# A change to a kernel

A Trainium2 kernel in raw Bass. Each change is traced through the code before it is run; then its result is given, and at the end why.

## The inputs

From the reference program:

~~~python
D_MODEL = 4096
BATCH = 1
SEQ = 256
DEPTH = 1
HEAD_DIM = 128
Q_BLOCK = 128
SUPER_LEN = 1024
ROPE_THETA = 10000.0
NORM_EPS = 1e-6
SB_HEADS = 4
DSA_HEADS = 4
DSA_KV_HEADS = 1
DSA_IDX_HEADS = 4
DSA_IDX_DIM = 64
DSA_TOPK = 256
NSA_HEADS = 4
NSA_KV_HEADS = 1
NSA_CMP_LEN = 32
NSA_CMP_STRIDE = 16
NSA_SLC_LEN = 32
NSA_N_SEL = 8
NSA_WINDOW = 512
NSA_FORCED_SCORE = 1e4
DIL_PATTERNS = ((128, 1), (512, 4), (2048, 16))
DIL_GROUPS = len(DIL_PATTERNS)
DIL_HEADS_PER_GROUP = 2
DIL_MAX_WINDOW = max(w for w, _ in DIL_PATTERNS)
N_BRANCHES = 4
GATE_RANK = 256
PEER_HEADS = 8
PEER_N_KEYS = 64
PEER_EXPERTS = PEER_N_KEYS ** 2
PEER_KEY_DIM = 128
PEER_TOPK = 16
SB_W = SB_HEADS * HEAD_DIM
DSA_Q_W = DSA_HEADS * HEAD_DIM
DSA_KV_W = DSA_KV_HEADS * HEAD_DIM
DSA_IQ_W = DSA_IDX_HEADS * DSA_IDX_DIM
NSA_Q_W = NSA_HEADS * HEAD_DIM
NSA_KV_W = NSA_KV_HEADS * HEAD_DIM
DIL_Q_W = DIL_GROUPS * DIL_HEADS_PER_GROUP * HEAD_DIM
DIL_KV_W = DIL_HEADS_PER_GROUP * HEAD_DIM
def setup_inputs(seed: int = 0) -> dict:
    key = jax.random.key(seed)
    ks = jax.random.split(key, 16)
    def nrm(k, shape, scale):
        return jax.random.normal(k, shape, jnp.float32) * scale
    return {
        'x': nrm(ks[0], (BATCH, SEQ, D_MODEL), 1.0),
        'norm_mix': 1.0 + nrm(ks[1], (DEPTH, D_MODEL), 0.02),
        'w_in': nrm(ks[2], (DEPTH, D_MODEL, IN_WIDTH), D_MODEL ** -0.5),
        'qk_gain': 1.0 + nrm(ks[3], (DEPTH, N_QK_GAINS, HEAD_DIM), 0.02),
        'nsa_pe': nrm(ks[4], (DEPTH, 2, NSA_CMP_LEN, HEAD_DIM), 0.1),
        'nsa_w1': nrm(ks[5], (DEPTH, 2, NSA_CMP_LEN, HEAD_DIM, HEAD_DIM), (NSA_CMP_LEN * HEAD_DIM) ** -0.5),
        'nsa_w2': nrm(ks[6], (DEPTH, 2, HEAD_DIM, HEAD_DIM), HEAD_DIM ** -0.5),
        'gate_down': nrm(ks[7], (DEPTH, D_MODEL, GATE_RANK), D_MODEL ** -0.5),
        'gate_up': nrm(ks[8], (DEPTH, N_BRANCHES, GATE_RANK, D_MODEL), GATE_RANK ** -0.5),
        'w_branch': nrm(ks[9], (DEPTH, BRANCH_WIDTH, D_MODEL), SB_W ** -0.5),
        'w_out': nrm(ks[10], (DEPTH, D_MODEL, D_MODEL), D_MODEL ** -0.5),
        'norm_ffn': 1.0 + nrm(ks[11], (DEPTH, D_MODEL), 0.02),
        'peer_wq': nrm(ks[12], (DEPTH, D_MODEL, PEER_HEADS * PEER_KEY_DIM), D_MODEL ** -0.5),
        'peer_subkeys': nrm(ks[13], (DEPTH, PEER_HEADS, 2, PEER_N_KEYS, PEER_KEY_DIM // 2), (PEER_KEY_DIM // 2) ** -0.5),
        'peer_u': nrm(ks[14], (DEPTH, PEER_EXPERTS, D_MODEL), D_MODEL ** -0.5),
        'peer_v': nrm(ks[15], (DEPTH, PEER_EXPERTS, D_MODEL), (PEER_HEADS * PEER_TOPK) ** -0.5),
    }
def setup_inputs(seed=0):
    import zlib
    import numpy as np
    out = dict(_drawn_inputs(seed))
    spreads = {}
    factors = {'norm_mix': 3.2, 'qk_gain': 8.0, 'nsa_pe': 3.708, 'norm_ffn': 23.199}
    for name, (base, spread) in spreads.items():
        noise = np.random.default_rng([zlib.crc32(name.encode()), seed]).standard_normal(out[name].shape)
        drawn = base * np.exp(spread * noise) if base else spread * noise
        out[name] = __import__('jax').numpy.asarray(drawn.astype(out[name].dtype))
    for name, factor in factors.items():
        out[name] = (out[name] * factor).astype(out[name].dtype)
    return out
~~~

## The kernel

This version passes the check below. Parts that the changes do not touch are left out, as marked.

~~~python
import numpy as np
import concourse.bass as bass
from concourse import mybir
F32 = mybir.dt.float32
F32R = mybir.dt.float32r
BF16 = mybir.dt.bfloat16
U32 = mybir.dt.uint32
ALU = mybir.AluOpType
ACT = mybir.ActivationFunctionType
AX = mybir.AxisListType.X
P = 128
S = 256
NT = S // P
D = 4096
# ... lines 15 to 32 left out
def in_cols(g):
    return slice(max(FIRST + 512 * (g - 1), 0), FIRST + 512 * g)
def in_width(g):
    return 512 if g else FIRST
HEADS = {
# ... lines 38 to 42 left out
RING = 4
LEAD = RING - 1
CPG = KT // 2
GRP = D // 512
# ... lines 47 to 50 left out
for _b in MERGE:
    MIX_CH[_b] = _c
    _c += GRP * (1 + MIX_K[_b] // 2)
CH_OUT = _c
CH_WQ = CH_OUT + GRP * CPG
CH_U = CH_WQ + 2 * CPG
CH_V = CH_U + GRP * CPG
CH_END = CH_V + GRP * CPG
GN_MIX = NG1
GN_OUT = GN_MIX + 2 * 4 * GRP
GN_WQ = GN_OUT + GRP
GN_U = GN_WQ + 2
GN_V = GN_U + GRP
CH_F = CH_V + 2 * CPG
PAIRS = GRP // 2
FAST = (0, 2, 4, 6, 8, 10)
# ... lines 67 to 69 left out
KB = 1024
# ... lines 71 to 76 left out
TURNS = [(52, 0, "i", (0,)), (53, 1, "i", (1,)), (54, 2, "i", (2,)),
# ... lines 78 to 81 left out
Z_TURN = 152
# ... lines 83 to 129 left out
def build(nc, io):
# ... lines 131 to 146 left out
    w_hi = at("w_hi", [P, RING, 1024], F32R, RG0 + 4 * RING * KB)
    w_lo = at("w_lo", [P, RING, 1024], F32R, RG0 + 8 * RING * KB)
# ... lines 149 to 166 left out
    def over(name, shape, col):
        first = PJ0 + col * 4 // 512 * 512
        second = PJ0 + (row + col * 4 + (0 if col else 511)) // 512 * 512
        return at(name + "_hi", shape, F32R, first), at(name + "_lo", shape, F32R, second)
# ... lines 171 to 252 left out
    h_rows = at("h_rows", [P, NT, D], F32, PJ0)
# ... lines 254 to 272 left out
    acc = nc.alloc_psum_tensor("acc", [P, 2, NT, 512], F32)
    side = nc.alloc_psum_tensor("side", [P, 4, 512], F32)
    def sems(*names):
        return [nc.alloc_semaphore(n) for n in names]
    raw_loaded = sems(*(f"raw_loaded{i}" for i in range(RING)))
    hi_ready, lo_ready, chunk_used = sems("hi_ready", "lo_ready", "chunk_used")
# ... lines 279 to 284 left out
    x_loaded = sems(*(f"x_loaded{n}" for n in range(GRP)))
    cmp_loaded = {n: nc.alloc_semaphore("cmp_loaded_" + n) for n in "abcd"}
    cmp_p1, cmp_r1, cmp_p2, cmp_split, cmp_summed = sems("cmp_p1", "cmp_r1", "cmp_p2", "cmp_split", "cmp_summed")
    stick_loaded, subkeys_loaded, iotas_loaded, stored = sems(
        "stick_loaded", "subkeys_loaded", "iotas_loaded", "stored")
    xt_hi_done, xt_lo_done = sems("xt_hi_done", "xt_lo_done")
    squares_done, rstd_ready, half_ready = sems("squares_done", "rstd_ready", "half_ready")
    head_ms_done, head_rstd_done, heads_ready = sems("head_ms_done", "head_rstd_done", "heads_ready")
    turned, turned_copied = sems("turned", "turned_copied")
    z_turned, z_hi_done, z_lo_done = sems("z_turned", "z_hi_done", "z_lo_done")
    index_ready, index_read, nsa_gate_ready = sems("index_ready", "index_read", "nsa_gate_ready")
    scores_ready, row_max_ready, exp_ready = sems("scores_ready", "row_max_ready", "exp_ready")
    probs_ready, probs_turned, probs_copied = sems("probs_ready", "probs_turned", "probs_copied")
    pv_done, out_hi_done, out_lo_done = sems("pv_done", "out_hi_done", "out_lo_done")
    cmp_blocks, cmp_hidden, cmp_act, cmp_out = sems("cmp_blocks", "cmp_hidden", "cmp_act", "cmp_out")
    cmp_square, cmp_rstd, cmp_normed, cmp_turned, cmp_ready = sems(
        "cmp_square", "cmp_rstd", "cmp_normed", "cmp_turned", "cmp_ready")
    stick_scores, stick_soft, stick_masked = sems("stick_scores", "stick_soft", "stick_masked")
    stick_sums, stick_arg, stick_exp, stick_weights = sems("stick_sums", "stick_arg", "stick_exp", "stick_weights")
    stick_out, stick_hi, stick_lo = sems("stick_out", "stick_hi", "stick_lo")
    gate_used, pq_turned, pq_copied = sems("gate_used", "pq_turned", "pq_copied")
    key_scores, picks_shifted, picks_exp = sems("key_scores", "picks_shifted", "picks_exp")
    picks_ready, picks_turned, picks_copied = sems("picks_ready", "picks_turned", "picks_copied")
    act_copied, = sems("act_copied")
    act_blocked, act_stored, act_moved = sems("act_blocked", "act_stored", "act_moved")
    mix_blocked, = sems("mix_blocked")
    mix_stored, mix_moved = sems("mix_stored0", "mix_stored1"), sems("mix_moved0", "mix_moved1")
    row_copied, row_blocked, row_stored, row_moved = sems("row_copied", "row_blocked", "row_stored", "row_moved")
    branch_half, term_half = sems("branch_half", "term_half")
# ... lines 314 to 319 stand in the diff
    wmat_ready, wmat_hi, wmat_lo = sems("wmat_ready", "wmat_hi", "wmat_lo")
    dve_chain, act_chain, pool_chain = sems("dve_chain", "act_chain", "pool_chain")
    def chain(eng, own):
        count = [0]
        def then(instruction):
            count[0] += 1
            instruction.then_inc(own, 1)
            eng.wait_ge(own, count[0])
        return then
    def put_part(n, g):
        return side[:, n % 2, :].rearrange("p (t g q) -> p g q t", g=2, q=32)[:, g]
    def pair_bank(i):
        return (GN_V + i) % 2
    def tile_rows(h):
        return slice(h * P, (h + 1) * P)
    def flat(ap):
        return ap.rearrange("p a b -> p (a b)")
    def by_block(tile):
        return tile.rearrange("p (h a j) -> p h a j", h=NT, a=4)
    def h_tile(k):
        if k < NX2:
            return x2_hi[:, k, :], x2_lo[:, k, :]
        return x3_hi[:, k - NX2, :], x3_lo[:, k - NX2, :]
    def row_part(q, j):
        return row_t[:, :, q % 2, j].rearrange("p a h j -> p h a j")
    def cmp_sums(w):
# ... lines 346 to 350 left out
    def mix_place(slot):
        for b in MERGE:
            per = 1 + MIX_K[b] // 2
            if MIX_CH[b] <= slot < MIX_CH[b] + GRP * per:
                return b, (slot - MIX_CH[b]) // per, (slot - MIX_CH[b]) % per
    def mix_end(b, n):
        return MIX_CH[b] + (n + 1) * (1 + MIX_K[b] // 2) - 1
    MIX_OUT = {mix_end(b, n) + LEAD: (b, n) for b in MERGE for n in range(GRP)}
    GATE_OUT = {MIX_CH[b] + n * (1 + MIX_K[b] // 2) + LEAD: (b, n) for b in MERGE for n in range(GRP)}
    OUT_OUT = {CH_OUT + (n + 1) * CPG + LEAD: n for n in range(GRP)}
    MIX_BLOCK = {mix_end("a", n) + LEAD + 1: n for n in range(GRP)}
    MIX_STORE = {mix_end("a", n) + LEAD + 5 + i: (n, (2 * i, 2 * i + 1)) for n in range(GRP) for i in range(2)}
    MIX_LOAD = {mix_end("a", n) + LEAD + 8: n for n in range(GRP)}
    MIX_HI = {mix_end("a", n) + LEAD + 8: n for n in range(GRP)}
    ROW_HI = {}
    for n in range(GRP):
        for j in range(2):
            at_slot = {NX2 // 4: CH_WQ + LEAD, GRP - 1: CH_WQ + 11}.get(n, CH_OUT + (n + 1) * CPG + LEAD + 9)
            ROW_HI[at_slot + j] = 2 * GRP + 2 * n + j
# ... lines 370 to 372 left out
    with nc.Block() as block:
        @block.sync
        def _(sp):
            def load(src, slot, width, used_by=None):
                if used_by is not None:
                    sp.wait_ge(lo_ready, used_by)
                sp.dma_start(w_raw[:, slot, 0:width], src).then_inc(raw_loaded[slot], 16)
            def load_xt(c):
                sp.dma_start(xt_raw[:, 2 * c:2 * c + 2, :], io["xt"][:, 2 * c:2 * c + 2, :]).then_inc(xt_loaded[c], 16)
# ... lines 382 to 385 left out
            def in_tile(chunk, cols):
                return io["w_in"][bass.ds(chunk, 1)].rearrange("a p (j n) -> (a p) j n", j=2)[:, :, cols]
            def load_in(chunk, g, slot, used_by=None):
                if used_by is not None:
                    sp.wait_ge(lo_ready, used_by)
                into = w_raw[:, slot, 0:2 * in_width(g)].rearrange("p (j n) -> p j n", j=2)
                end = FIRST + SKEW * g
                if g:
                    sp.dma_start(into[:, :, 0:512 - end], in_tile(chunk - CPG, slice(end - SKEW, W1C)))\
                        .then_inc(raw_loaded[slot], 16)
                sp.dma_start(into[:, :, in_width(g) - end:], in_tile(chunk, slice(0, end)))\
                    .then_inc(raw_loaded[slot], 16)
# ... lines 398 to 402 left out
            for c in range(CPG, 3 * CPG):
                load_in(c, c // CPG, c % RING, c - RING + 1)
                if 0 <= c - CPG - CONST_AT < len(constants):
                    name, t, loaded = constants[c - CPG - CONST_AT]
                    sp.dma_start(t[:], io[name]).then_inc(loaded, 16)
            for g in range(3, NG1):
                with sp.Fori(g * CPG // RING, (g + 1) * CPG // RING) as m:
                    for c in range(RING):
                        load_in(m * RING + c, g, c, m * RING + (c - RING + 1))
                if g == 6:
                    sp.wait_ge(cmp_hidden, 4)
                    sp.dma_start(dil[:], io["dil"]).then_inc(dil_loaded, 16)
            def stream(first, last):
                with sp.Fori((first - CH_MIX) // RING, (last - CH_MIX) // RING) as g:
                    for c in range(RING):
                        load(io["stream"][bass.ds(g * RING + c, 1)].rearrange("a p n -> (a p) n"), c, 1024,
                             g * RING + (CH_MIX + c - RING + 1))
            def mix_store(n, parts):
                sp.wait_ge(mix_blocked, n + 1)
                if n >= 2:
                    sp.wait_ge(mix_moved[n % 2], 16 * (n // 2))
                for a in parts:
                    sp.dma_start(mix_d[n % 2][:, :, a].rearrange("b i x -> i b x"), mix_blk[n % 2][32 * a:32 * a + 32])\
                        .then_inc(mix_stored[n % 2], 16)
            def mix_load(n):
                sp.wait_ge(mix_stored[n % 2], 64 * (n // 2 + 1))
                if n >= 2:
                    sp.wait_ge(xt_lo_done, KT + 2 * (n - 1))
                sp.dma_start(mix_t[n % 2][:].rearrange("p a q k h j -> p (a q k h j)"),
                             mix_d[n % 2].rearrange("b i a x -> (b i) (a x)")).then_inc(mix_moved[n % 2], 16)
            first, last = min(MIX_STORE) // RING * RING, -(-(max(MIX_LOAD) + 1) // RING) * RING
            stream(CH_MIX, first)
            for s in range(first, last):
                load(io["stream"][s - CH_MIX], s % RING, 1024, s - RING + 1)
                if s in MIX_STORE:
                    mix_store(*MIX_STORE[s])
                if s in MIX_LOAD:
                    mix_load(MIX_LOAD[s])
            stream(last, CH_F)
            with sp.Fori(1, PAIRS) as m:
                for c in range(2 * CPG):
# ... lines 444 to 456 stand in the diff
                wh = [w_hi[:, slot, j * width:(j + 1) * width] for j in range(2)]
                wl = [w_lo[:, slot, j * width:(j + 1) * width] for j in range(2)]
                o = [acc[:, parity, h, 0:width] for h in range(NT)]
                pe.wait_ge(hi_ready, chunk + 1)
                for j in range(2):
                    for h in range(NT):
                        pe.matmul(o[h], lhs(k0 + j, h)[0], wh[j], start=first and j == 0, stop=False)
                for j in range(2):
                    for h in range(NT):
                        pe.matmul(o[h], lhs(k0 + j, h)[1], wh[j], start=False, stop=False)
                pe.wait_ge(lo_ready, chunk + 1)
                for j in range(2):
                    for h in range(NT):
                        mm = pe.matmul(o[h], lhs(k0 + j, h)[0], wl[j], start=False, stop=last and j == 1)
                mm.then_inc(chunk_used, 1)
            def first_products(chunk, slot, width):
                pe.wait_ge(hi_ready, chunk + 1)
                wh = [w_hi[:, slot, j * width:(j + 1) * width] for j in range(2)]
                wl = [w_lo[:, slot, j * width:(j + 1) * width] for j in range(2)]
                k0, o = 2 * chunk, [acc[:, 0, h, 0:width] for h in range(NT)]
                for j in range(2):
                    pe.wait_ge(xt_hi_done, k0 + j + 1)
                    for h in range(NT):
                        pe.matmul(o[h], xt(k0 + j, h)[0], wh[j], start=k0 + j == 0, stop=False)
                for j in range(2):
                    pe.wait_ge(xt_lo_done, k0 + j + 1)
                    for h in range(NT):
                        pe.matmul(o[h], xt(k0 + j, h)[1], wh[j], start=False, stop=False)
                pe.wait_ge(lo_ready, chunk + 1)
                for j in range(2):
                    for h in range(NT):
                        mm = pe.matmul(o[h], xt(k0 + j, h)[0], wl[j], start=False, stop=k0 + j == KT - 1)
                mm.then_inc(chunk_used, 1)
# ... lines 490 to 493 left out
            def branch_products(chunk, slot, lhs, k0, first, last, before):
                pe.wait_ge(hi_ready, chunk + 1)
                wh = [w_hi[:, slot, j * 512:(j + 1) * 512] for j in range(2)]
                wl = [w_lo[:, slot, j * 512:(j + 1) * 512] for j in range(2)]
                for h in range(NT):
                    if first and h == 0 and before:
                        pe.wait_ge(term_half, before)
                    elif first:
                        bank(0, (GN_MIX + 1) // 2 + before)
                    o = acc[:, 0, h, :]
                    for j in range(2):
                        pe.matmul(o, lhs(k0 + j, h)[0], wh[j], start=first and j == 0, stop=False)
                    for j in range(2):
                        pe.matmul(o, lhs(k0 + j, h)[1], wh[j], start=False, stop=False)
                    if h == 0:
                        pe.wait_ge(lo_ready, chunk + 1)
                    for j in range(2):
                        mm = pe.matmul(o, lhs(k0 + j, h)[0], wl[j], start=False, stop=last and j == 1)
                    if last and h == 0:
                        mm.then_inc(branch_half, 1)
                mm.then_inc(chunk_used, 1)
            def xt(k, h):
                return xt_hi[:, k, tile_rows(h)], xt_lo[:, k, tile_rows(h)]
# ... lines 517 to 525 left out
            def turn(n):
# ... lines 527 to 542 left out
                for i, blk in enumerate(blocks):
# ... lines 544 to 554 left out
            def turn_z():
                last = max(n for n, t in enumerate(TURNS) if t[0] < Z_TURN)
                pe.wait_ge(turned_copied, last + 1)
# ... lines 558 to 562 left out
            def index_scores(h):
# ... lines 564 to 567 left out
                for i in range(4):
                    half = slice(64 * (i % 2), 64 * (i % 2) + 64)
# ... lines 570 to 599 left out
            def scores(i):
# ... lines 601 to 618 left out
                for r, (q, key) in enumerate(pairs):
# ... lines 620 to 693 left out
            def score_keys(n):
                pe.wait_ge(subkeys_loaded, 16)
                pe.wait_ge(pq_copied, 2 * n + 2)
                for h in range(NT):
                    for r in range(4):
                        for i in range(2):
                            half, c = slice(64 * i, 64 * i + 64), h * S + r * 64
# ... lines 701 to 722 left out
            def between(s):
                for n, t in enumerate(TURNS):
# ... lines 725 to 736 left out
                for i, at_slot in enumerate(PASS_AT):
# ... lines 738 to 760 left out
            for s in range(CH_MIX):
# ... lines 762 to 764 left out
                else:
                    if c == 0:
                        bank(g % 2, g // 2)
                    products(g % 2, s, s % RING, xt, 2 * c, in_width(g), c == 0, c == CPG - 1)
                between(s)
            for s in range(CH_MIX, CH_OUT):
                b, n, j = mix_place(s)
                before = MERGE.index(b) * GRP + n
# ... lines 773 to 784 left out
            for s in range(CH_OUT, CH_V):
# ... lines 786 to 789 left out
                if g in (0, GRP):
                    base_q = 0 if g == 0 else KT // 2
                    pe.wait_ge(xt_lo_done, KT + base_q + c + 1)
                products(gn % 2, s, s % RING, xt if s < CH_WQ else x2, 2 * c, 512, c == 0, c == CPG - 1)
                between(s)
            for s in range(CH_V, CH_V + CPG):
# ... lines 796 to 799 left out
                products(GN_V % 2, s, s % RING, xt, 2 * c, 512, c == 0, c == CPG - 1)
                between(s)
            def group_one():
                bank((GN_V + 1) % 2, (GN_V + 1) // 2)
                for s in range(CH_V + CPG, CH_F):
                    c = s - CH_V - CPG
                    products((GN_V + 1) % 2, s, s % RING, xt, 2 * c, 512, c == 0, c == CPG - 1)
# ... lines 807 to 810 left out
            def ring(slot):
                return [[w[:, slot, j * 512:(j + 1) * 512] for j in range(2)] for w in (w_hi, w_lo)]
            def wait_block(m, i, h):
                if m > 1:
                    pe.wait_ge(block_free, 4 * (m - 2) + 2 * i + h + 1)
                elif h == 0:
                    bank(pair_bank(i), (GN_V + 2 + i) // 2)
            def fast_products(m, kp):
                n, a = fast_count(m, kp), CH_F + (m - 1) * 2 * CPG + 2 * kp
                first, last = kp == FAST[0], kp == FAST[-1]
# ... lines 821 to 824 left out
                c11, c21, c12 = (acc[:, pair_bank(i), h, :] for i, h in ((0, 0), (0, 1), (1, 0)))
                def from_t():
                    for d in range(2):
                        pe.wait_ge(t_hi_done, 2 * n + d + 1)
                        pe.wait_ge(t_lo_done, 2 * n + d + 1)
                        if d == 0:
                            thrice(side[:, 1, :], s_tile[0], t, 0, first, last)
                            thrice(side[:, 3, :], s_tile[2], t, 1, first, last)
                        else:
                            mm = thrice(side[:, 2, :], s_tile[1], t, 2, first, last)
                    return mm
                p1 = side[:, 0, :]
                of_ring = ((p1, xt(2 * kp, 0), wa, 0), (c11, xt(2 * kp + 1, 0), wa, 1), (c12, s_tile[3], wb, 1))
                def by_hi(i):
                    o, x, w, j = of_ring[i]
                    pe.wait_ge(hi_ready, a + 1 + i // 2)
                    if first and i:
                        wait_block(m, i - 1, 0)
                    pe.matmul(o, x[0], w[0][j], start=first, stop=False)
                    pe.matmul(o, x[1], w[0][j], start=False, stop=False)
                def by_lo(i):
                    o, x, w, j = of_ring[i]
                    pe.wait_ge(lo_ready, a + 1 + i // 2)
                    mm = pe.matmul(o, x[0], w[1][j], start=False, stop=last and i == 0)
                    if i:
                        mm.then_inc(chunk_used, 1)
                if first and m > 1:
                    pe.wait_ge(pure_free, m - 1)
                if first and m == 1:
                    pe.wait_ge(gates_put, ROUNDS)
                    pe.wait_ge(s_lo_done, 4)
                by_hi(0)
                if first:
                    from_t()
                by_hi(1)
                by_hi(2)
                for i in range(3):
                    by_lo(i)
                if not first:
                    from_t()
# ... lines 865 to 882 stand in the diff
                                pe.matmul(o, xt(2 * kp + j, h)[p], w[0][j],
                                          start=kp == 1 and h == 1 and p == 0 and j == 0, stop=False)
# ... lines 885 to 891 stand in the diff
            group_one()
            for m in range(1, PAIRS):
                for kp in range(CPG):
                    if kp in FAST:
                        fast_products(m, kp)
                    else:
                        plain_products(m, kp)
        @block.scalar
        def _(act):
            then = chain(act, act_chain)
            act.dma_start(g_mix[:], io["g_mix"]).then_inc(g_mix_loaded, 16)
            nc.scalar.preload_act_table(ACT.Sigmoid)
            def hi(chunk, slot, width, m4):
                act.wait_ge(raw_loaded[slot], raw_parts(m4) * 16)
                if not (isinstance(chunk, int) and chunk < RING):
                    act.wait_ge(chunk_used, chunk - (RING - 1))
                nc.scalar.activation(w_hi[:, slot, 0:width], w_raw[:, slot, 0:width], ACT.Copy).then_inc(hi_ready, 1)
            def squares(i, ms):
                h, half = i // 2, slice((i % 2) * 2048, (i % 2) * 2048 + 2048)
                if ms is ms_x:
                    act.wait_ge(rows_loaded[i], 32)
                    out = rows[:, h, half]
                else:
                    evacuated(act, GN_WQ - 1)
                    if i > 1:
# ... lines 917 to 920 left out
            def evacuate_in(g):
                act.wait_ge(chunk_used, g * CPG + CPG)
# ... lines 923 to 927 left out
                for h in range(NT):
                    e = nc.scalar.activation(proj[:, h, in_cols(g)], acc[:, g % 2, h, 0:in_width(g)],
# ... lines 930 to 947 left out
            def load_cmp(n):
# ... lines 949 to 952 left out
                for first, parts in {"a": ((0, 4),), "b": ((4, 4),), "c": ((12, 2), (14, 1), (15, 1)), "d": ((8, 4),)}[n]:
                    l0 = 4 * (first % 8)
                    act.dma_start(cmp_in[first][:], io["cmp_w1"][first // 8][:, l0:l0 + 4 * parts, :])\
# ... lines 956 to 1018 left out
            def gates(s, b, n):
                before = MERGE.index(b) * GRP + n
                act.wait_ge(chunk_used, s - LEAD + 1)
                if before >= 2:
                    act.wait_ge(gate_used, before - 1)
                for h in range(NT):
                    e = nc.scalar.activation(gate[:, n % 2, h, :], acc[:, 1, h, :], ACT.Sigmoid)
# ... lines 1026 to 1033 left out
            def h_hi(q):
                n, k = (q - KT // 2) // 2, 2 * (q - KT // 2)
                act.wait_ge(row_moved, 16 * (n + 1))
                if k >= NX2:
                    act.wait_ge(chunk_used, CH_WQ)
# ... lines 1039 to 1077 left out
            def queries(n):
                gn = GN_WQ + n
                act.wait_ge(rstd_ready, 2)
                act.wait_ge(chunk_used, CH_WQ + (n + 1) * CPG)
                for h in range(NT):
                    e = nc.scalar.activation(peer_q[:, h, n * 512:(n + 1) * 512], acc[:, gn % 2, h, :], ACT.Copy,
# ... lines 1084 to 1099 left out
            def put_act(g):
                act.wait_ge(chunk_used, CH_U + (g + 1) * CPG)
                if g:
                    act.wait_ge(act_blocked, g)
                for h in range(NT):
                    e = nc.scalar.activation(act_rows[:, :, :, h, :].rearrange("p b k j -> p k b j"),
                                             acc[:, (GN_U + g) % 2, h, :].rearrange("p (k b j) -> p k b j", b=4, j=32),
# ... lines 1107 to 1118 left out
            def between(s):
                for half in range(2):
                    if s - half in ROWS_AT:
                        i = ROWS_AT.index(s - half)
                        part = slice((i % 2) * 2048 + half * 1024, (i % 2) * 2048 + half * 1024 + 1024)
                        act.wait_ge(xt_lo_done, KT)
                        act.dma_start(rows[:, i // 2, part], io["x"][:, i // 2, part]).then_inc(rows_loaded[i], 16)
# ... lines 1126 to 1132 left out
                for n, t in enumerate(TURNS):
# ... lines 1134 to 1147 left out
                for i, at_slot in enumerate(PASS_AT):
# ... lines 1149 to 1178 left out
                for ch0, take, bring in ((CH_OUT, rows_out, rows_in), (CH_U, act_out, act_in)):
                    n, at_slot = divmod(s - ch0 - CPG, CPG)
                    if 0 <= n < GRP and at_slot in MOVE_OUT:
                        i = MOVE_OUT.index(at_slot)
                        take(n, (2 * i, 2 * i + 1))
                    if 0 <= n < GRP and at_slot == MOVE_IN:
# ... lines 1185 to 1211 left out
            def hi_half(chunk, slot):
                act.wait_ge(raw_loaded[slot], raw_parts(chunk // RING) * 16)
                act.wait_ge(chunk_used, chunk - (RING - 1))
                nc.scalar.activation(w_hi[:, slot, 512:1024], w_raw[:, slot, 512:1024], ACT.Copy).then_inc(hi_ready, 1)
# ... lines 1216 to 1223 left out
            for m in range(1, PAIRS):
# ... lines 1225 to 1233 left out
        def _(dve):
            then = chain(dve, dve_chain)
            def lo(chunk, slot, width):
                dve.wait_ge(hi_ready, chunk + 1)
                nc.vector.tensor_tensor(w_lo[:, slot, 0:width], w_raw[:, slot, 0:width],
                                        w_hi[:, slot, 0:width].bitcast(F32), ALU.subtract).then_inc(lo_ready, 1)
            def los(base_chunk, c0, c1, width=1024):
                for c in range(c0, c1):
                    lo(base_chunk + c, c % RING, width)
            def norm_piece(br, i):
                c0, roped_n, normed, spans = HEADS[br]
# ... lines 1245 to 1247 left out
                heads = proj[:, h, c0:c0 + normed * HD].rearrange("p (a b) -> p a b", b=HD)
                roped = proj[:, h, c0:c0 + roped_n * HD].rearrange("p (a b) -> p a b", b=HD)
                if i < 2:
# ... lines 1251 to 1256 left out
                    nc.vector.tensor_reduce(ms, tmp, AX, ALU.add).then_inc(head_ms_done, 1)
# ... lines 1258 to 1266 left out
                else:
# ... lines 1268 to 1274 left out
                    else:
                        both = proj[:, h, c0:c0 + roped_n * HD].rearrange("p (a b) -> p a b", b=64)
                        cos = rope[:, 0, h, :].unsqueeze(1).broadcast_to([P, 2 * roped_n, 64])
                        then(nc.vector.tensor_tensor(both, both, cos, ALU.mult))
                        nc.vector.tensor_tensor(roped, roped, tmp, ALU.add).then_inc(heads_ready, 1)
                        dve.wait_ge(heads_ready, n + 1)
            def read_index(h):
# ... lines 1282 to 1284 left out
                for i in range(4):
# ... lines 1286 to 1288 left out
                    if i:
                        then(nc.vector.tensor_tensor(total, total, one, ALU.add))
                dve.nop().then_inc(index_read, 1)
                then(nc.vector.tensor_tensor(total, total, causal[:, h, 0:nk], ALU.add))
            def select(h, last):
# ... lines 1294 to 1298 left out
                if last:
                    then(nc.vector.tensor_scalar(one, total, -2e38, NEG, ALU.is_gt, ALU.mult))
                    then(nc.vector.tensor_tensor(sel_mask[:, h, 0:nk], one, causal[:, h, 0:nk], ALU.min))
            def compressed_blocks():
                dve.wait_ge(turned_copied, 4)
                for w in range(2):
                    src = feat["b"][:, 5 + w, :].rearrange("p (n l) -> p l n", l=16)
                    for a in range(2):
                        e = nc.vector.tensor_tensor(
                            cmp_b[:, w, a * 16:(a + 1) * 16, :], src[:, :, a:a + NCMP],
                            pe_t[:, w, a * 16:(a + 1) * 16].unsqueeze(2).broadcast_to([P, 16, NCMP]), ALU.add)
# ... lines 1310 to 1325 left out
            def cmp_sum():
                dve.wait_ge(cmp_hidden, 4)
                for w in range(2):
                    e = nc.vector.tensor_reduce(cmp_h[:, w, :], cmp_sums(w).rearrange("p (b n) -> p n b", n=NCMP),
                                                AX, ALU.add)
                e.then_inc(cmp_summed, 1)
            def cmp_squares():
# ... lines 1333 to 1335 left out
                nc.vector.tensor_reduce(k_ms, k_sq[:], AX, ALU.add).then_inc(cmp_square, 1)
# ... lines 1337 to 1344 left out
            def mask_scores(i):
# ... lines 1346 to 1352 left out
                if br == "d":
                    dve.wait_ge(dil_loaded, 16)
                    banks = side[:, 0:3, :].rearrange("p a (b c) -> p (a b) c", c=S)
                    for s in range(2):
                        e = nc.vector.scalar_tensor_tensor(
                            out=probs[:, 3 * s:3 * s + 3, :], in0=banks[:, 3 * s:3 * s + 3, 0:nk],
                            scalar=SCALE, in1=dil[:, h, :, 0:nk], op0=ALU.mult, op1=ALU.add)
# ... lines 1360 to 1362 left out
                else:
# ... lines 1364 to 1366 left out
                    then(nc.vector.scalar_tensor_tensor(
                        out=p, in0=src, scalar=SCALE, in1=mask.unsqueeze(1).broadcast_to([P, 4, nk]),
                        op0=ALU.mult, op1=ALU.add))
# ... lines 1370 to 1372 left out
            def normalise(i):
# ... lines 1374 to 1378 left out
                if br == "d":
                    then(nc.vector.tensor_reduce(row_den[:, 0:2], row_den[:, 0:6].rearrange("p (s g) -> p s g", g=3),
                                                 AX, ALU.add))
# ... lines 1382 to 1387 left out
                if br == "d":
                    sg = probs[:].rearrange("p (s g) k -> p s g k", g=3)
                    then(nc.vector.tensor_tensor(sg[:, :, 0, :], sg[:, :, 0, :], sg[:, :, 1, :], ALU.add))
                    then(nc.vector.tensor_tensor(sg[:, :, 0, :], sg[:, :, 0, :], sg[:, :, 2, :], ALU.add))
# ... lines 1392 to 1410 left out
            def stick_mask(u):
                dve.wait_ge(stick_soft, u + 1)
                dve.wait_ge(stick_loaded, 48)
                sp = heads2(stick_l[u])
                then(nc.vector.scalar_tensor_tensor(out=sp, in0=heads2(stick_z[u]), scalar=0.0, in1=sp,
                                                    op0=ALU.max, op1=ALU.add))
                nc.vector.tensor_tensor(sp, sp, strict2, ALU.mult).then_inc(stick_masked, 1)
            def stick_args(u):
# ... lines 1419 to 1421 left out
                then(nc.vector.tensor_tensor(e2, heads2(stick_z[u]), sums, ALU.add))
# ... lines 1423 to 1433 left out
            def merge(s, b, n):
                before = MERGE.index(b) * GRP + n
# ... lines 1436 to 1438 left out
                for h in range(NT):
                    if h == 0:
                        dve.wait_ge(branch_half, before + 1)
                    else:
                        dve.wait_ge(chunk_used, s - LEAD + 1)
                    dst = rows[:, h, n * 512:(n + 1) * 512] if b == MERGE[0] else gate[:, n % 2, h, :]
                    nc.vector.tensor_tensor(dst, acc[:, 0, h, :], gate[:, n % 2, h, :], ALU.mult)\
# ... lines 1446 to 1449 left out
                else:
                    if b == "a":
                        for h in range(NT):
                            term = rows[:, h, n * 512:(n + 1) * 512].rearrange("p (k b j) -> p k b j", b=4, j=32)
                            e = nc.vector.tensor_tensor(
                                mix_rows[:, :, :, h, :].rearrange("p b k j -> p k b j"), term,
                                gate[:, n % 2, h, :].rearrange("p (k b j) -> p k b j", b=4, j=32), ALU.add)
                    else:
                        term = rows[:, :, n * 512:(n + 1) * 512]
                        e = nc.vector.tensor_tensor(term, term, gate[:, n % 2], ALU.add)
                    e.then_inc(gate_used, 1)
            def block_mix(n):
                dve.wait_ge(gate_used, 3 * GRP + n + 1)
# ... lines 1463 to 1496 left out
            def add_rows(g, ch0, parity, rows=rows):
                dve.wait_ge(chunk_used, g * CPG + (ch0 + CPG))
                for h in range(NT):
                    dst = rows[:, h, bass.ds(g * 512, 512)]
                    e = nc.vector.tensor_tensor(dst, acc[:, parity, h, :], dst, ALU.add)
                e.then_inc(bank_free[parity], 1)
            def rank_keys(h, r, second):
                if r % UNITS == 0 and not second:
                    dve.wait_ge(act_copied, 2 * (r // UNITS) + h + 1)
                part = slice(8 * second, 8 * second + 8)
# ... lines 1507 to 1515 left out
            def pair_grid(h, r0):
                v = key_v[:, h, r0:r0 + UNITS]
                c0 = 0
                for i0, n, w in ROW_WIDTHS:
                    out = cand[:, :, c0:c0 + n * w].rearrange("p u (i j) -> p u i j", j=w)
                    e = nc.vector.tensor_tensor(
                        out, v[:, :, 0, i0:i0 + n].unsqueeze(3).broadcast_to([P, UNITS, n, w]),
                        v[:, :, 1, 0:w].unsqueeze(2).broadcast_to([P, UNITS, n, w]), ALU.add)
                    c0 += n * w
                then(e)
            def rank_pairs(h, r, second):
                part = slice(8 * second, 8 * second + 8)
# ... lines 1528 to 1536 left out
            def row_table():
# ... lines 1538 to 1541 left out
                c0 = 0
                for i0, n, w in ROW_WIDTHS:
                    if i0:
                        then(nc.vector.tensor_scalar(row_at[:, i0:i0 + n], iotas[:, i0:i0 + n], float(w),
                                                     float(c0 - i0 * w), ALU.mult, ALU.add))
                    c0 += n * w
# ... lines 1548 to 1557 left out
            def look_up(h, r0, i, part):
# ... lines 1559 to 1568 left out
                else:
                    then(nc.vector.tensor_reduce(picks[:, h, i, r0:r0 + UNITS, :], look[:], AX, ALU.add))
            def split_place(h, r0):
# ... lines 1572 to 1577 left out
                then(nc.vector.tensor_tensor(c, c, pair_f[:, 0], ALU.add))
# ... lines 1579 to 1601 left out
            def weigh_picks():
                dve.wait_ge(picks_exp, 1)
                then(nc.vector.tensor_reduce(soft_den, pv, AX, ALU.add))
# ... lines 1605 to 1625 left out
            def one_hots(n):
                t = slice(n * HOT, (n + 1) * HOT)
# ... lines 1628 to 1647 left out
            def add_gates(n):
                dve.wait_ge(gates_hi, n + 1)
                w = wmat[:, :, n * HOT:(n + 1) * HOT]
                nc.vector.tensor_tensor(w, put_part(n, 1), w, ALU.add).then_inc(gates_put, 1)
# ... lines 1652 to 1658 left out
            def wmat_lo_part(q):
                dve.wait_ge(wmat_hi, q + 1)
                if q == 4:
                    dve.wait_ge(chunk_used, CH_V)
                if q == 12:
                    dve.wait_ge(act_stored, 64 * GRP)
# ... lines 1665 to 1667 left out
            def between(s):
# ... lines 1669 to 1672 left out
                for h, at_slot in enumerate(INDEX_READ):
# ... lines 1674 to 1695 left out
                for i, at_slot in enumerate(PASS_AT):
# ... lines 1697 to 1721 left out
                if 0 <= n < GRP and at_slot == BLOCK:
# ... lines 1723 to 1742 left out
                if s == CH_V + CPG + LEAD:
                    dve.wait_ge(h_loaded, 64)
                    add_rows(0, CH_V, GN_V % 2, h_rows)
# ... lines 1746 to 1751 left out
            def s_sum(i):
                x = wmat[:, 0:4 * NF].rearrange("p (q e j) (h t) -> p q e j h t", e=2, j=2, h=NT)[:, :, 0]
                a11, a21, a12, a22 = (x[:, :, j, h] for j in range(2) for h in range(NT))
                in0, in1, op = ((a21, a22, ALU.add), (s_raw[:, 0], a11, ALU.subtract),
# ... lines 1756 to 1790 left out
            def lo_half(chunk, slot):
                dve.wait_ge(hi_ready, chunk + 1)
                nc.vector.tensor_tensor(w_lo[:, slot, 512:1024], w_raw[:, slot, 512:1024],
                                        w_hi[:, slot, 512:1024].bitcast(F32), ALU.subtract).then_inc(lo_ready, 1)
            def block_rows_of(m, i, h):
                n = 2 * m + i
                return h_rows[:, h, n * 512:(n + 1) * 512]
            def add_pure(m, step):
                u, v = sums[0][:], sums[1][:]
                p1, p5, p6, p7 = (side[:, i, :] for i in range(4))
                if step == 0:
                    dve.wait_ge(t_used, m * NF)
                    c = block_rows_of(m, 0, 0)
                    nc.vector.tensor_tensor(c, p1, c, ALU.add)
                    then(nc.vector.tensor_copy(u, p1))
                elif step == 1:
                    then(nc.vector.tensor_tensor(u, p6, u, ALU.add))
                    then(nc.vector.tensor_tensor(v, p5, u, ALU.add))
                elif step == 2:
                    c = block_rows_of(m, 1, 0)
                    nc.vector.tensor_tensor(c, c, v, ALU.add)
                    then(nc.vector.tensor_tensor(u, p7, u, ALU.add))
                else:
                    c = block_rows_of(m, 0, 1)
                    nc.vector.tensor_tensor(c, c, u, ALU.add)
                    then(nc.vector.tensor_tensor(v, p5, u, ALU.add))
                    c = block_rows_of(m, 1, 1)
                    nc.vector.tensor_tensor(c, c, v, ALU.add).then_inc(pure_free, 1)
            def add_block(m, i, h):
                s = CH_F + m * 2 * CPG - 2 + i
                if h == 0:
                    dve.wait_ge(half_done, 2 * (m - 1) + i + 1)
                else:
                    dve.wait_ge(chunk_used, s + 1)
                c = block_rows_of(m, i, h)
                nc.vector.tensor_tensor(c, acc[:, pair_bank(i), h, :], c, ALU.add).then_inc(block_free, 1)
            def end_of_pair(m, i):
                if m == 0:
                    if i == 1:
                        add_rows(1, CH_V, pair_bank(1), h_rows)
                else:
                    for h in range(NT):
                        add_block(m, i, h)
# ... lines 1834 to 1838 left out
                if s < CPG:
                    for k in (2 * s, 2 * s + 1):
                        dve.wait_ge(xt_hi_done, k + 1)
                        nc.vector.scalar_tensor_tensor(
                            out=xt_lo[:, k, :], in0=xt_raw[:, k, :], scalar=g_mix[:, k:k + 1],
                            in1=xt_hi[:, k, :].bitcast(F32), op0=ALU.mult, op1=ALU.subtract).then_inc(xt_lo_done, 1)
                lo(s, s % RING, 2 * chunk_width(s))
                between(s)
            for m in range(1, PAIRS):
                for kp in range(CPG):
                    s = CH_F + (m - 1) * 2 * CPG + 2 * kp
                    if kp == 1:
                        end_of_pair(m - 1, 0)
                    lo(s, s % RING, 1024)
                    if kp in FAST:
                        lo_half(s + 1, (s + 1) % RING)
                        t_lo_part(m, kp)
                        continue
                    if kp == 1:
                        end_of_pair(m - 1, 1)
                    if kp in (13, 14):
                        add_pure(m, 2 * (kp - 13))
                    lo(s + 1, (s + 1) % RING, 1024)
                    if kp + 1 in FAST:
                        t_sums(m, kp + 1)
                    elif kp == CPG - 1 and m + 1 < PAIRS:
# ... lines 1865 to 1872 stand in the diff
            def rsqrt_mean(out, total, n, parts=P):
                w = out.shape[1]
                then(nc.gpsimd.tensor_scalar(out, total, 1.0 / n, EPS, ALU.mult, ALU.add))
                return nc.gpsimd.tensor_tensor(out, out, half_exp[0:parts, 0:w], ALU.pow)
            def row_rstd(rstd, ms, squares):
                pool.wait_ge(squares_done, squares)
                halves = ms.rearrange("p (h a) -> p h a", a=2)
                then(nc.gpsimd.tensor_tensor(rstd, halves[:, :, 0], halves[:, :, 1], ALU.add))
                rsqrt_mean(rstd, rstd, D).then_inc(rstd_ready, 1)
            def branch_rstd(br):
                for h in range(NT):
                    pool.wait_ge(head_ms_done, "bcd".index(br) * NT + h + 1)
                    n = HEADS[br][2]
                    rsqrt_mean(head_rstd[br, h][:, 0:n], head_ms[br, h][:, 0:n], HD).then_inc(head_rstd_done, 1)
            pool.wait_ge(half_ready, 1)
            row_rstd(rstd_x, ms_x, 4)
            branch_rstd("b")
            branch_rstd("c")
            pool.wait_ge(cmp_square, 1)
            rsqrt_mean(k_rstd, k_ms, HD, NCMP).then_inc(cmp_rstd, 1)
            branch_rstd("d")
            pool.wait_ge(chunk_used, CH_MIX)
            for s in range(NT):
                pool.dma_start(strict[:, s * S:S + s * P], io["strict"][:, s, s * P:S]).then_inc(stick_loaded, 16)
            pool.dma_start(tri[:], io["tri"]).then_inc(stick_loaded, 16)
            pool.wait_ge(gate_used, len(MERGE) * GRP)
            pool.dma_start(iotas[:], io["iotas"]).then_inc(iotas_loaded, 16)
            for i in range(2):
                pool.wait_ge(mix_moved[i], 16 * (GRP // 2))
            for n in range(GRP):
                pool.wait_ge(chunk_used, CH_OUT + 2 + 12 * n)
                pool.dma_start(rows[:, :, n * 512:(n + 1) * 512], io["x"][:, :, n * 512:(n + 1) * 512])\
                    .then_inc(x_loaded[n], 16)
            pool.wait_ge(chunk_used, CH_WQ)
            pool.dma_start(subkeys[:], io["subkeys"]).then_inc(subkeys_loaded, 16)
            row_rstd(rstd_h, ms_h, 8)
            evacuated(pool, GN_WQ - 1)
            for h in range(NT):
                pool.wait_ge(chunk_used, CH_WQ + CPG * (h + 1))
                pool.dma_start(io["h"][:, h, :], rows[:, h, :]).then_inc(h_stored, 16)
            pool.wait_ge(chunk_used, CH_V)
            pool.wait_ge(h_stored, 32)
            for q in range(4):
                pool.wait_ge(chunk_used, CH_V + 3 * q)
                pool.dma_start(h_rows[:, :, q * 1024:(q + 1) * 1024], io["h"][:, :, q * 1024:(q + 1) * 1024])\
                    .then_inc(h_loaded, 16)
            pool.wait_ge(h_loaded, 64)
            for n in range(GRP - 2):
                if n < 2:
                    pool.wait_ge(bank_free[(GN_V + n) % 2], (GN_V + n) // 2 + 1)
                else:
                    pool.wait_ge(block_free, 2 * (n - 1))
                pool.dma_start(io["out"][:, :, n * 512:(n + 1) * 512],
                               h_rows[:, :, n * 512:(n + 1) * 512]).then_inc(stored, 16)
            pool.wait_ge(stored, 16 * (GRP - 2))
# ... lines 1928 to 1931 left out
def kernel(x, norm_mix, w_in, qk_gain, nsa_pe, nsa_w1, nsa_w2, gate_down, gate_up, w_branch, w_out,
# ... lines 1933 to 1970 left out
    host = {
        "w_in": tiles(w1, W1C).reshape(-1, P, 2 * W1C),
        "stream": stream,
        "xt": arr["x"][0].T.reshape(KT, P, S).transpose(1, 0, 2),
# ... lines 1975 to 1993 left out
    io, maps = {}, {}
    for n, a in host.items():
        io[n] = nc.dram_tensor("in_" + n, a.shape, F32, kind="ExternalInput").ap()
        maps["in_" + n] = a
    out = nc.dram_tensor("out_h", (1, S, D), F32, kind="ExternalOutput").ap()
    io["h"] = nc.dram_tensor("h_rows_d", (P, NT, D), F32, kind="Internal").ap()
    io["out"] = out.rearrange("a (h p) d -> p (a h) d", p=P)
    io["gains"] = io["gains"].rearrange("a g d -> a (g d)").broadcast_to([P, 8 * HD]).rearrange("p (g d) -> p g d", d=HD)
    build(nc, io)
    r = run_bass_kernel_spmd(nc, [maps], core_ids=[0])
    return r.results[0]["out_h"]
~~~

## The check

Each version is built for the chip and then run in the instruction-level simulator with its race detector on. The run must end, and the outputs must be finite and agree with the reference within bounds. A version can fail by a data race, a semaphore race, a deadlock, NaN or inf, wrong values, a read of memory that it has not written, or a refusal by the build. The simulator fills memory that was never written with NaN and refuses most reads of bytes that still belong to an earlier tile.

## Change 1, to the kernel above

~~~diff
--- before.py
+++ after.py
@@ -314,6 +314,7 @@
     s_made, s_hi_done, s_lo_done = sems("s_made", "s_hi_done", "s_lo_done")
     t_made, t_hi_done, t_lo_done, t_used = sems("t_made", "t_hi_done", "t_lo_done", "t_used")
     half_done, pure_free, block_free, last_stored = sems("half_done", "pure_free", "block_free", "last_stored")
+    left_done, = sems("left_done")
     gates_hi = nc.alloc_semaphore("gates_hi")
     h_stored, h_loaded, gates_put = sems("h_stored", "h_loaded", "gates_put")
     hot_c_ready, hot_q_ready, scattered = sems("hot_c_ready", "hot_q_ready", "scattered")
@@ -444,13 +445,12 @@
                     place = CH_V - CH_MIX + (c % 2) * CPG + c // 2
                     load(io["stream"][bass.ds(m * (2 * CPG) + place, 1)].rearrange("a p n -> (a p) n"), c % RING, 1024,
                          m * (2 * CPG) + (CH_V + c - RING + 1))
-            for i in range(2):
-                n = GRP - 2 + i
-                for h in range(NT):
-                    sp.wait_ge(block_free, 4 * (PAIRS - 2) + 2 * i + h + 1)
-                    sp.dma_start(io["out"][:, h, n * 512:(n + 1) * 512],
-                                 h_rows[:, h, n * 512:(n + 1) * 512]).then_inc(last_stored, 16)
-            sp.wait_ge(last_stored, 16 * 2 * NT)
+            first = (GRP - 2) * 512
+            for i, (h, c0, c1) in enumerate(((0, 0, 512), (1, 0, 512), (0, 512, 1024), (1, 512, 768), (1, 768, 1024))):
+                sp.wait_ge(block_free, 4 * (PAIRS - 2) + i + 1)
+                sp.dma_start(io["out"][:, h, first + c0:first + c1],
+                             h_rows[:, h, first + c0:first + c1]).then_inc(last_stored, 16)
+            sp.wait_ge(last_stored, 16 * 5)
         @block.tensor
         def _(pe):
             def products(parity, chunk, slot, lhs, k0, width, first, last):
@@ -865,18 +865,35 @@
                 if first:
                     wait_block(m, 0, 1)
                 thrice(c21, xt(2 * kp + 1, 1), t, 3, first, False).then_inc(t_used, 1)
+            def last_products(slot, kp):
+                for side_n in range(2):
+                    cols = slice(side_n * 256, side_n * 256 + 256)
+                    o = side[:, side_n, 0:256]
+                    for j in range(2):
+                        wh, wl = (w[:, slot, j * 512:(j + 1) * 512][:, cols] for w in (w_hi, w_lo))
+                        xh, xl = xt(2 * kp + j, 1)
+                        pe.matmul(o, xh, wh, start=j == 0, stop=False)
+                        pe.matmul(o, xl, wh, start=False, stop=False)
+                        mm = pe.matmul(o, xh, wl, start=False, stop=j == 1)
+                    if side_n == 0:
+                        mm.then_inc(left_done, 1)
+                return mm
             def plain_products(m, kp):
                 s = CH_F + (m - 1) * 2 * CPG + 2 * kp
                 for i in range(2):
                     slot, last = (s + i) % RING, kp == CPG - 1
                     w = ring(slot)
-                    if not last and not (i == 1 and kp == 1):
+                    if not last and not (i == 1 and kp == 1) and s + i != CH_END - 3:
                         products(pair_bank(i), s + i, slot, xt, 2 * kp, 512, False, False)
                         continue
                     pe.wait_ge(hi_ready, s + i + 1)
                     for h in range(NT):
                         if kp == 1 and h == 1:
                             wait_block(m, 1, 1)
+                        if s + i == CH_END - 1 and h == 1:
+                            pe.wait_ge(pure_free, m)
+                            mm = last_products(slot, kp)
+                            continue
                         o = acc[:, pair_bank(i), h, :]
                         for p in range(2):
                             for j in range(2):
@@ -885,7 +902,8 @@
                         if h == 0:
                             pe.wait_ge(lo_ready, s + i + 1)
                         for j in range(2):
-                            mm = pe.matmul(o, xt(2 * kp + j, h)[0], w[1][j], start=False, stop=last and j == 1)
+                            stop = last or (s + i == CH_END - 3 and h == 1)
+                            mm = pe.matmul(o, xt(2 * kp + j, h)[0], w[1][j], start=False, stop=stop and j == 1)
                         if last and h == 0:
                             mm.then_inc(half_done, 1)
                     mm.then_inc(chunk_used, 1)
@@ -1865,8 +1883,20 @@
                         t_sums(m + 1, 0)
                     if kp in (13, 14):
                         add_pure(m, 2 * (kp - 13) + 1)
-            for i in range(2):
-                end_of_pair(PAIRS - 1, i)
+            dve.wait_ge(pure_free, PAIRS - 1)
+            dve.wait_ge(chunk_used, CH_END - 2)
+            c = block_rows_of(PAIRS - 1, 1, 1)
+            then(nc.vector.tensor_tensor(c, acc[:, pair_bank(1), 1, :], c, ALU.add))
+            end_of_pair(PAIRS - 1, 0)
+            add_block(PAIRS - 1, 1, 0)
+            for side_n in range(2):
+                if side_n == 0:
+                    dve.wait_ge(left_done, 1)
+                else:
+                    dve.wait_ge(chunk_used, CH_END)
+                cols = slice(side_n * 256, side_n * 256 + 256)
+                c = block_rows_of(PAIRS - 1, 1, 1)[:, cols]
+                nc.vector.tensor_tensor(c, side[:, side_n, 0:256], c, ALU.add).then_inc(block_free, 1)
         @block.gpsimd
         def _(pool):
             then = chain(pool, pool_chain)
~~~

### Trace

1. The hunks in order.
   - Hunk 1 allocates one semaphore, `left_done`.
   - Hunk 2 replaces the SP tail. Four output DMAs become five, `block_free` thresholds go to one more value, and the final wait is `last_stored` 80.
   - Hunk 3 adds `last_products`, which writes `side[:, 0, 0:256]` and `side[:, 1, 0:256]`. It also routes chunk CH_END-3 through the hand-written path and sends chunk CH_END-1, h=1 to `last_products` behind a `pure_free` wait.
   - Hunk 4 sets `stop` early for h=1 of CH_END-3.
   - Hunk 5 replaces the DVE tail. It adds one early evacuation of `acc[:, pair_bank(1), 1]`, then three block adds, then two 256-column adds from `side`.

2. Which chunks are meant? `S = 256` and D = 4096. KT = 32 follows from `xt` being reshaped to (KT, P, S), so CPG = 16, GRP = 8 and PAIRS = 4. CH_END = CH_V + 128 and CH_F = CH_V + 32. For m=3, `s = CH_F + 64 + 2*kp`. At kp=14, s = CH_V+124 and s+1 = CH_V+125 = CH_END-3. At kp=15, s = CH_END-2 and s+1 = CH_END-1. FAST ends at 10, so both are plain. All special cases are pair column i=1, except CH_END-2, which is i=0.

3. Chunk CH_END-3 by hand. `last` is False and kp=14, so without the new clause it would go to `products`. It now waits `hi_ready`, runs h=0 and h=1 over p and j with `start` False because kp is not 1, waits `lo_ready` at h=0, and runs the lo terms. For h=1 the last one (j=1) carries stop. `half_done` is not raised because `last` is False, and `chunk_used` rises once through the printed `mm.then_inc(chunk_used, 1)`. The three terms hi·hi, lo·hi and hi·lo are the same as those of `products`.

4. Chunk CH_END-1 by hand. h=0 accumulates into `acc[:, pair_bank(1), 0]`, waits `lo_ready`, stops, and raises `half_done`. h=1 waits `pure_free >= 3` and calls `last_products(slot, 15)`. `continue` skips the normal matmuls, and `mm` is the last matmul of column half 1, which then raises `chunk_used` to CH_END. Per half the calls are j=0 with start on xh·wh, then xl·wh and xh·wl, then j=1 without start, with stop on the final one. Rows are `xt(30, 1)` and `xt(31, 1)`, the same k as in the passing line. Weight columns are 0:256 and 256:512 of each j. The start flag clears bits over its own 2 KiB bank only, and the two halves sit in different banks. No product is lost or doubled.

5. Could the side banks still be in use by `add_pure`? Bank 0 is p1 and bank 1 is p5. `add_pure(3, 0)` and step 1 run at kp=13, steps 2 and 3 at kp=14. The last p5 read is `then(nc.vector.tensor_tensor(v, p5, u, ALU.add))` in step 3, chained, so DVE waits for its completion before issuing the final add that carries `then_inc(pure_free, 1)`. The copy and add of p1 in step 0 precede several chained waits. `pure_free` rises once per m, so 3 can only be m=3's. PE's wait closes the write-after-read on both banks.

6. Does that PE wait make a cycle? DVE reaches step 3 after `lo(s + 1)` of kp=14, needing `t_used` at m*NF, raised by fast products up to kp=10, and `hi_ready`. Nothing there needs chunk CH_END-1. DVE's kp=15 `lo` calls come after step 3 and before its tail, so PE's `lo_ready` wait is also fed. No cycle.

7. DVE tail, first lines. `pure_free >= 3` orders the read of block (1,1) after step 3's unchained write; the Trainium skill warns that same-engine program order does not make a Vector read-after-write safe, and this wait covers it. `chunk_used >= CH_END-2` means chunks through CH_END-3 are complete, since chunk k raises the count to k+1. The read is `acc[:, pair_bank(1), 1, :]`. Is PE still writing that bank? CH_END-2 writes the two `pair_bank(0)` banks; CH_END-1 writes `pair_bank(1)`, h=0, and the two side banks. `acc` is 2x2x2 KiB, so each (parity, h) is its own bank. The skill's rule on collisions per bank and quadrant is therefore met, and the accumulation group there was stopped in step 3.

8. DVE tail, the blocks. `end_of_pair(3, 0)` gives `add_block(3,0,0)` with `half_done >= 5` and `add_block(3,0,1)` with `chunk_used >= CH_END-1`. `add_block(3,1,0)` waits `half_done >= 6`. PE raises 5 at h=0 of CH_END-2 and 6 at h=0 of CH_END-1, both on the stop matmul. While DVE reads `pair_bank(1)`, h=0, PE writes only side. The removed loop's `add_block(3,1,1)` is replaced by the early add plus the two halves.

9. The two halves. `left_done >= 1` is raised on the last matmul into side bank 0, and PE matmuls complete in program order. DVE then reads bank 0 while PE writes bank 1: different banks. The second half waits `chunk_used >= CH_END`. `c[:, cols]` was last written by the chained full-width add, whose completion DVE has awaited. Each add has one PSUM input and an fp32 SBUF output, which is legal.

10. `block_free` counts. Pairs 1 and 2 give 8. The tail raises 9 (0,0), 10 (0,1), 11 (1,0), 12 left, 13 right, all from DVE in order. SP waits 8+i+1 = 9..13, with slices (0,0:512), (1,0:512), (0,512:1024), (1,512:768), (1,768:1024) from column 3072: the same order. Pool's largest wait is 2*(5-1) = 8 and PE's is 8, so neither shifts. The DMA of columns 512:768 can overlap the DVE add on 768:1024, with disjoint bytes.

11. Completion. Five DMAs of 16 make 80, and the wait is `16 * 5`; only the full sum is awaited, so shared completion is harmless. Reassigning `first` in the SP body comes after `stream(CH_MIX, first)` and the loop that used it; `stream` has its own parameters. In `last_products` the generator unpacks to two APs and closes over `slot`, `j` and `cols`, all bound.

12. Semaphore budget. Several lines that allocate semaphores are left out, so the exact total cannot be formed; one more is small.

13. Weighing. No fault was met. The riskiest new access is PE's start into side banks 0 and 1 while DVE may still hold p1 or p5; `pe.wait_ge(pure_free, m)` closes it. The next is the early read of the (1,1) accumulator, closed by `dve.wait_ge(chunk_used, CH_END - 2)` and the rerouting of CH_END-1. The forecast is a run that ends with matching values.

Verdict before the run: it passes the check (chance of passing: 92 in 100).

### Result

The version passed the check. It also gave the right result on a Trainium2 chip.

## Why change 1 passed

A near version failed with a data race:

~~~text
RaceCondition: Single-core race (core 0)
READ(h_rows_168) without proper synchronization with prior op WRITE(h_rows_168) which is DVE instruction #1833, but this READ is only synchronized with DVE instructions through #1832.
Prior Instruction I-19314 : DVE TensorTensor wait:S[dve_chain]>=428 out=[dt.float32@h_rows_168_set+7680:[[8192, 128], [1, 512]]] in=[dt.float32@h_rows_168_set+7680:[[8192, 128], [1, 512]], dt.float32@sums1_176_set:[[512, 128], [1, 512]]] op=AluOpType.add  update:S[pure_free]++1
[cut]
~~~

From that version to this one:

~~~diff
--- before.py
+++ after.py
@@ -1884,4 +1884,5 @@
                     if kp in (13, 14):
                         add_pure(m, 2 * (kp - 13) + 1)
+            dve.wait_ge(pure_free, PAIRS - 1)
             dve.wait_ge(chunk_used, CH_END - 2)
             c = block_rows_of(PAIRS - 1, 1, 1)
~~~

The tightest place is the first new add of the DVE tail. It reads and rewrites block (1,1) of the last pair in `h_rows`, which step 3 of `add_pure` has just written with an unchained add carrying `.then_inc(pure_free, 1)`. The line `dve.wait_ge(pure_free, PAIRS - 1)` waits for that add.

The near version lacks only this line. Its message names DVE #1833, an add at `h_rows` offset 7680 = 4096 + 7*512 that updates `pure_free`, and a READ synchronized only through #1832. The reader is not printed, but it is very likely the early add. The remaining wait, `chunk_used` at `CH_END - 2`, rests on `lo_ready` only up to chunk CH_END-3, and that `lo` is issued at kp=14 before step 3. The chained add before #1833 is covered; #1833 is not. PE's own `pure_free` wait comes later, in CH_END-1.

Before the change the block was read after `chunk_used` reached CH_END. PE had then waited on the `lo_ready` of kp=15, which DVE raises after #1833.

The deciding rule is in the message and a skill page: DVE program order alone does not make a read-after-write safe.

The trace in hindsight. The forecast was right. Step 7 decided it: it names the unchained write of step 3, the Vector read-after-write rule and the `pure_free` wait. Step 5 closes the reuse of the two side banks, and step 9 the second add to the block after the chained one. Step 13 ranks the side-bank start first and closes the early accumulator read with the `chunk_used` wait; the near run shows that the `h_rows` side of the same add needs the `pure_free` wait of step 7 as well. Step 12 rests on left-out semaphore lines; the passing build settles it. Step 6 takes `NF` from left-out lines; the completed run settles that no cycle arises.

To carry over. When an evacuation is moved earlier on the Vector queue, check that its new semaphore wait still covers the last unchained Vector write to the same SBUF block, by following which earlier increments that wait implies.
